# Two-layer adaLN transformer with four attention groups and context tokens

A Trainium2 kernel in raw Bass, and a series of changes to it. Each change is traced through the code, then its result is given.

`Plan` first lists the whole computation as steps and gives every step its buffer slots and cumulative semaphore counts. Five engine programs then walk the same step list. SP streams weight blocks through the three-slot `raw` ring, TensorE fills the PSUM banks `big`, `tb` and `ob`, and ScalarE and VectorE evacuate them and normalise, and with Pool split values into high and low halves for three-product matmuls. Within an attention step each unit is scored, exponentiated, transposed through `tb` into `pt` and multiplied by `vals`, with ScalarE's copies `LAG` units behind its exponentials. Order between engines comes only from `wait_ge` on counts such as `hi_done`, `lo_done`, `t_ready` and `ada_done`, and reused banks wait for the count stored in `big_free`, `t_free` or `o_free`.

## The inputs

The reference program's inputs, by name, type and shape:

~~~text
x: float32 [1, 512, 1024]
c: float32 [1, 1024]
ctx: float32 [1, 256, 1024]
c_ctx: float32 [1024]
w_ada: float32 [2, 1024, 6144]
b_ada: float32 [2, 6144]
norm_attn_g: float32 [2, 1024]
w_in: float32 [2, 1024, 2400]
na_rpb: float32 [2, 4, 15, 31]
mla_q_norm_g: float32 [2, 192]
mla_w_uq: float32 [2, 192, 384]
mla_kv_norm_g: float32 [2, 128]
mla_w_ukv: float32 [2, 128, 512]
swa_sink: float32 [2, 4]
diff_lambda: float32 [2, 4, 32]
diff_norm_g: float32 [2, 64]
w_out: float32 [2, 1024, 1024]
norm_mlp_g: float32 [2, 1024]
w_up: float32 [2, 1024, 4096]
w_down: float32 [2, 4096, 1024]
final_norm_g: float32 [1024]
~~~

## The kernel

This version passes the check below. Parts that the changes do not touch are left out, as marked.

~~~python
from contextlib import ExitStack
import numpy as np
import concourse.bass as bass
from concourse import mybir
P = 128
D = 1024
KT = D // P
S, C = 512, 256
TOK = S + C
DEPTH = 2
HEADS, DH = 4, 64
GRID_W = 64
NA_COLS = 16
QLORA, KVLORA, ROPE = 192, 128, 32
NCHUNK = 32
NQ = 4
CPQ = NCHUNK // NQ
NADA = 6 * KT
ACOLS = 512
AHC = 6 * D // ACOLS
AKB = D // (2 * P)
EPS = 1e-6
NEG = -1e30
LOWEST = -3.0e38
ROPE_BASE = 10000.0
LAM_INIT = [0.8 - 0.6 * float(np.exp(-0.3 * l)) for l in range(DEPTH)]
GROUPS = "ACBD"
TILES = {
# ... lines 29 to 32 left out
}
TILE0 = {"A": 0, "B": 6, "C": 9, "D": 13}
NIN = 19
MIX0 = {"A": 0, "B": 2, "C": 4, "D": 6}
SCALE = {"A": DH ** -0.5, "B": (DH + ROPE) ** -0.5, "C": DH ** -0.5, "D": (DH // 2) ** -0.5}
V_BADA, V_GATTN, V_GMLP, V_GQ, V_GKV, V_DNG, V_SINK, V_LAM = 0, 48, 56, 64, 66, 67, 68, 72
V_LEN = 72 + 128
M_ID, M_ONES, M_BONES, M_P64, M_P32, M_REP, M_RROT = range(7)
RAW, WR, ZR, PR = 3, 3, 3, 4
LAG = 3
F32 = mybir.dt.float32
F32R = mybir.dt.float32r
ALU = mybir.AluOpType
ACT = mybir.ActivationFunctionType
AXX = mybir.AxisListType.X
def segs(width):
    return [(0, S)] + ([(S, C)] if width > S else [])
class Step:
    def __init__(self, kind=None, acc=None, b=None, br=None, c=None, col=None, comps=None, done=None, first=None,
                 g=None, gin=None, h=None, hb=None, hi=None, hs=None, i=None, j=None, job=None, jobs=None, kt=None,
                 l=None, last=None, lo=None, loc=None, m=None, mix=None, mul=None, n=None, pieces=None, qlo=None,
# ... lines 54 to 111 left out
class Plan:
    def __init__(self):
        self.n = {}
        self.raw = []
        self.raw_free = []
        self.big_free = []
        self.t_free = []
        self.o_free = []
        self.z_free = [[] for _ in range(ZR)]
        self.nz = 0
        self.steps = []
        self.build()
    def tick(self, name):
        self.n[name] = self.n.get(name, 0) + 1
        return self.n[name]
    def add(self, kind, **kw):
        s = Step(kind=kind, **kw)
        self.steps.append(s)
        return s
    def big(self):
        self.big_free.append(None)
        return len(self.big_free) - 1, self.tick("big_ready")
    def tbank(self):
        self.t_free.append(None)
        return len(self.t_free) - 1, self.tick("t_ready")
    def wblock(self, name, l, idx):
        b = Step(i=self.tick("split_done"))
        b.source = (name, l, idx)
        return b
    def hilo(self):
        return self.tick("hi_done"), self.tick("lo_done")
    def ada(self, l, count, where, double=False):
        for _ in range(count):
            i = self.ada_next[l]
            if i >= AHC * AKB:
                return
            self.ada_next[l] += 1
            if not double:
                self.ada_sum()
            s = self.add("ada", l=l, i=i, j=i // AKB, kt=2 * (i % AKB))
            s.where, s.par = where, (s.j % 2 if double else 1)
            s.part = self.tick("ada_part")
            s.lo_before = self.n.get("lo_done", 0)
            if double:
                self.ada_sum()
            if i % AKB == AKB - 1:
                self.ada_pending = s
    def ada_sum(self):
        s, self.ada_pending = self.ada_pending, None
        if s is None:
            return
        tu, tr = self.tbank()
        done = self.tick("ada_done")
        self.t_free[tu] = ("ada_done", done)
        for t in range(ACOLS // P):
            self.ada_at[s.l, s.j * (ACOLS // P) + t] = done
        a = self.add("adasum", l=s.l, j=s.j, tu=tu, tr=tr, done=done)
        a.where, a.par, a.part = s.where, s.par, s.part
    def ssq(self, m, width):
        a = self.tick("sq_done")
        d = self.tick("acc_done") if m else None
        self.add("ssq", m=m, width=width, sq=a, acc=d).pool = False
    def stat(self, width):
        su, br = self.big()
        std = self.tick("std_done")
        self.big_free[su] = ("std_done", std)
        self.add("stat", width=width, su=su, br=br, std=std, acc=self.n["acc_done"])
        return std
    def norm(self, l, which, width, std):
        hs = []
        for _ in range(KT):
            if which == "final":
                hs.append(self.tick("y_done"))
            else:
                t = self.tick("t_done")
                hs.append((t, *self.hilo()))
        self.h_at = hs
        self.z_free = [[] for _ in range(ZR)]
        self.add("norm", l=l, which=which, width=width, std=std, hs=hs)
    def zslot(self):
        z = self.nz % ZR
        self.nz += 1
        w, self.z_free[z] = self.z_free[z], []
        return z, w
    def inproj(self, l, g, last):
        self.nz = 0
        self.gin += {"A": 0, "C": 2, "B": 3, "D": 0}[g]
# ... lines 199 to 386 left out
    def build(self):
        self.nu = 0
        self.gin = 0
        self.ada_next = [0] * DEPTH
        self.ada_at = {}
        self.ada_pending = None
        self.last_out = None
        for m in range(KT):
            self.ssq(m, TOK)
            self.steps[-1].after, self.steps[-1].pool = None, True
        std = self.stat(TOK)
        self.ada(0, 4 * AKB, "pb", double=True)
        self.ada_sum()
        for l in range(DEPTH):
            self.norm(l, "attn", TOK, std)
            st = None
            for g in GROUPS:
                self.inproj(l, g, st)
                st = self.attention(l, g)
            self.outproj(l, st)
            width = TOK if l < DEPTH - 1 else S
# ... lines 408 to 423 left out
        first_norm = [s for s in self.steps if s.kind == "norm"][0]
        first_norm.ahead = blocks[0:3]
        for b in blocks:
            b.before = blocks[b.i - 1 - WR].end if b.i > WR else 0
        for s in self.steps:
            if s.kind == "ada":
                s.n = len(self.raw)
                self.raw.append(("ada", s.l, s.i))
                self.raw_free.append(("ada_part", s.part))
            for b in s.ahead:
                b.n = len(self.raw)
                self.raw.append(b.source)
                self.raw_free.append(("split_done", b.i))
            s.loads = len(self.raw)
    def outproj(self, l, st):
        g = st.g
        width = TOK if l < DEPTH - 1 else S
        for hb in range(2):
            b = self.wblock("out", l, MIX0[g] + hb)
# ... lines 443 to 455 left out
def build_program(nc, xt, cvec, vecs, gfin, mats, rope, maskna, masksw, rpb, wuq, wukv,
# ... lines 457 to 460 left out
    with ExitStack() as ctx:
        def sb(name, shape, dt=F32):
            return ctx.enter_context(nc.sbuf_tensor(name, shape, dt))
# ... lines 464 to 488 left out
        MX, MX2, NM, L, ES, R, RL = range(7)
        big = [ctx.enter_context(nc.psum_tensor(f"big{i}", [P, 1024], F32)) for i in range(2)]
        tb = [ctx.enter_context(nc.psum_tensor(f"tb{i}", [P, 512], F32)) for i in range(2)]
        ob = [ctx.enter_context(nc.psum_tensor(f"ob{i}", [P, 512], F32)) for i in range(2)]
        def semaphore(name):
            return ctx.enter_context(nc.semaphore(name))
        acc_done = semaphore("acc_done")
        ada_done = semaphore("ada_done")
        ada_part = semaphore("ada_part")
        bias_done = semaphore("bias_done")
        big_ready = semaphore("big_ready")
        cexp_done = semaphore("cexp_done")
        cn_done = semaphore("cn_done")
        const_in = semaphore("const_in")
        diff_done = semaphore("diff_done")
        dve_step = semaphore("dve_step")
        exp_done = semaphore("exp_done")
        group_in = semaphore("group_in")
        half_done = semaphore("half_done")
        hi_done = semaphore("hi_done")
        hi_split = semaphore("hi_split")
        lam_dot = semaphore("lam_dot")
        lam_exp = semaphore("lam_exp")
        ln_done = semaphore("ln_done")
        lo_done = semaphore("lo_done")
        mix_done = semaphore("mix_done")
        mix_half = semaphore("mix_half")
        nmax_done = semaphore("nmax_done")
        o_ready = semaphore("o_ready")
        osum_done = semaphore("osum_done")
        pnorm_done = semaphore("pnorm_done")
        r_done = semaphore("r_done")
        relu_done = semaphore("relu_done")
        rope_done = semaphore("rope_done")
        silu_done = semaphore("silu_done")
        split_done = semaphore("split_done")
        sq_done = semaphore("sq_done")
        std_done = semaphore("std_done")
        t_done = semaphore("t_done")
        t_ready = semaphore("t_ready")
        u2_done = semaphore("u2_done")
        x_done = semaphore("x_done")
        x_in = semaphore("x_in")
        y_done = semaphore("y_done")
        z_done = semaphore("z_done")
        zeros_done = semaphore("zeros_done")
        raw_in = [semaphore(f"raw_in{i}") for i in range(RAW)]
        bias_in = [semaphore(f"bias_in{i}") for i in range(2)]
        out_done = [semaphore(f"out_done{i}") for i in range(PR)]
        sems = {"split_done": split_done, "t_ready": t_ready, "lo_done": lo_done, "z_done": z_done, "exp_done": exp_done,
                "bias_done": bias_done, "x_done": x_done, "relu_done": relu_done, "std_done": std_done,
                "rope_done": rope_done, "ada_done": ada_done, "ada_part": ada_part,
                "mix_done": mix_done}
        block = ctx.enter_context(nc.Block())
        def big_free(use):
            name, value = plan.big_free[use - 2]
            return sems[name], value
        def t_free(use):
            name, value = plan.t_free[use - 2]
            return sems[name], value
        def qk(slot, part):
            return arena[:, 2 * slot + part, :]
        vals = arena[:, 12:16, :].rearrange("p a b -> p (a b)").rearrange(
            "p (t h s d) -> p t h s d", t=6, h=HEADS, s=2)
        def ada_acc(s, v):
            k = 2 * s.par + v
            return pb[:, k, 0:ACOLS] if s.where == "pb" else gs[:, k * ACOLS:(k + 1) * ACOLS]
        def as32(ap):
            return ap.bitcast(F32)
# ... lines 558 to 562 left out
        def _(sp):
# ... lines 564 to 567 left out
            def blocks_until(n):
                nonlocal at
                while at < n:
                    name, l, idx = plan.raw[at]
                    if at >= RAW:
                        freed_by, value = plan.raw_free[at - RAW]
                        sp.wait_ge(sems[freed_by], value)
                    sp.dma_start(raw[:, at % RAW, :], dram[name][l, idx]).then_inc(raw_in[at % RAW], 16)
                    at += 1
            blocks_until(2)
            sp.dma_start(x[:, :, :], xt).then_inc(x_in, 16)
            for s in steps:
                blocks_until(s.loads)
                if s.kind == "in":
                    if s.first:
# ... lines 583 to 585 left out
                        if s.g == "A":
                            if s.l:
                                sp.wait_ge(ada_done, plan.ada_at[s.l, NADA - 1])
                            for h in range(2):
                                sp.dma_start(gs[:, h * 1024:(h + 1) * 1024], rpb[s.l, h]).then_inc(bias_in[h], 16)
# ... lines 591 to 597 left out
                if s.kind == "attn" and s.g == "A":
                    for h in range(2, HEADS):
                        sp.wait_ge(bias_done, max(u.bias[1] for u in s.units if u.h == h - 2 and u.biased))
                        sp.dma_start(gs[:, (h - 2) * 1024:(h - 1) * 1024], rpb[s.l, h]).then_inc(bias_in[h - 2], 16)
                if s.kind == "norm" and s.which == "final":
# ... lines 603 to 608 left out
        def _(pool):
            def split_lo(b):
                pool.wait_ge(hi_split, b.i)
                sl = (b.i - 1) % WR
                pool.tensor_tensor(w_lo[:, sl, :], raw[:, b.n % RAW, :], as32(w_hi[:, sl, :]), ALU.subtract).then_inc(split_done, 1)
            for s in steps:
                if s.kind == "ssq" and s.pool:
# ... lines 616 to 622 left out
                if s.kind == "attn" and s.g != "D":
                    width = TOK if s.l < DEPTH - 1 else S
                    if s.prev_out:
                        pool.wait_ge(big_ready, s.prev_out)
                    for t in range(2):
                        pool.wait_ge(osum_done, max(j.sum for j in s.jobs if j.h // 2 == t))
                        zz = z[:, t, 0:width]
                        pool.tensor_copy(mix_hi[:, t, 0:width], zz).then_inc(mix_half, 1)
                        pool.wait_ge(mix_half, s.mix[t])
                        pool.tensor_tensor(mix_lo[:, t, 0:width], zz, as32(mix_hi[:, t, 0:width]), ALU.subtract).then_inc(mix_done, 1)
        @block.scalar
        def _(act):
            def hi_copy(dst, src, value):
                act.activation(dst, src, ACT.Copy).then_inc(hi_done, 1)
            def rope_hi(s_hi, s_sum, src, slot, width):
                act.wait_ge(rope_done, s_sum)
                hi_copy(qk(slot, 0)[:, 0:width], src, s_hi)
            def rsqrt(dst, tmp, total, n, value):
                act.activation(tmp, total, ACT.Ln, bias=eps[:, :], scale=1.0 / n).then_inc(ln_done, 1)
                act.wait_ge(ln_done, value)
                act.activation(dst, tmp, ACT.Exp, scale=-0.5).then_inc(std_done, 1)
            def split_hi(b):
                act.wait_ge(raw_in[b.n % RAW], 16 * (b.n // RAW + 1))
                if b.before:
                    act.wait_ge(big_ready, b.before)
                act.activation(w_hi[:, (b.i - 1) % WR, :], raw[:, b.n % RAW, :], ACT.Copy).then_inc(hi_split, 1)
            act.wait_ge(const_in, 16 * 5)
            act.activation(amul[:, :, :], cv[:, :, :], ACT.Exp, scale=-1.0).then_inc(cexp_done, 1)
            act.wait_ge(x_in, 16)
            act.wait_ge(zeros_done, 2)
            for s in steps:
# ... lines 654 to 675 left out
                elif s.kind == "in":
# ... lines 677 to 680 left out
                    else:
                        for name, value in s.zwait:
                            act.wait_ge(sems[name], value)
                        act.activation(z[:, s.z, 0:s.width], src, ACT.Copy).then_inc(z_done, 1)
                elif s.kind == "vpost":
                    for p in s.pieces:
                        act.wait_ge(t_ready, p.tr)
                        src = tb[p.tu % 2][:, 0:p.n * P].rearrange("p (t h d) -> p t h d", t=p.n, h=2)
                        hi_copy(vals[:, p.kt:p.kt + p.n, 2 * s.slot:2 * s.slot + 2, 0, :], src, p.hi)
                elif s.kind == "rope":
                    rope_hi(s.hi, s.sum, z[:, s.z, 0:s.width], s.slot, s.width)
                elif s.kind == "bprep":
                    act.wait_ge(ada_done, s.ada_before)
                    act.wait_ge(z_done, s.zd)
                    act.activation(pb[:, 0, 0:s.wq], z[:, 0, 0:s.wq], ACT.Square).then_inc(sq_done, 1)
                    act.activation(pb[0:DH, 1, 0:s.wq], z[0:DH, 1, 0:s.wq], ACT.Square).then_inc(sq_done, 1)
                    act.activation(pb[:, 2, :], z[:, 2, :], ACT.Square).then_inc(sq_done, 1)
                    act.wait_ge(big_ready, s.ssq_q[1])
# ... lines 699 to 705 left out
                    act.wait_ge(big_ready, s.qr[1])
                    act.wait_ge(cn_done, s.cn[1])
                    act.activation(pb[:, 3, 0:s.wq], big[s.qr[0] % 2][:, 0:s.wq], ACT.Copy).then_inc(z_done, 1)
                    for t, (u, hl) in enumerate(s.k):
                        act.wait_ge(big_ready, u[1])
                        hi_copy(qk(3 + t, 0), big[u[0] % 2][:, 0:TOK], hl[0])
                    rope_hi(s.qhl[0], s.qrope, pb[:, 3, 0:s.wq], 2, s.wq)
                    for t, (u, hl) in enumerate(s.v):
                        act.wait_ge(t_ready, u[1])
                        hi_copy(vals[:, 2 * t:2 * t + 2, :, 0, :],
                                tb[u[0] % 2][:, :].rearrange("p (t h d) -> p t h d", t=2, h=HEADS), hl[0])
                elif s.kind == "attn":
                    sc = SCALE[s.g]
                    act.wait_ge(ada_done, s.ada_before)
                    if s.g == "D":
                        act.wait_ge(lam_dot, 2 * s.l + 2)
                        act.activation(lam[:, 2:4], lam[:, 0:2], ACT.Exp).then_inc(lam_exp, 1)
                    for i in range(len(s.units) + LAG + 1):
                        j = i - LAG - 1
                        if 0 <= j < len(s.units) and s.units[j].job.tiles[-1][0] == s.units[j].qt and s.units[j].last:
                            job = s.units[j].job
                            act.wait_ge(o_ready, job.ready)
                            if job.ou >= 2:
                                act.wait_ge(osum_done, plan.o_free[job.ou - 2])
                            act.activation(otmp[:, job.ou % 2, :], ob[job.ou % 2][DH:P, 0:2 * P], ACT.Copy).then_inc(half_done, 1)
                        j = i - LAG
                        if 0 <= j < len(s.units) and s.units[j].last:
                            u = s.units[j]
                            qc = (u.qt % 2) * P
                            k0 = s.jobs.index(u.job)
                            if k0:
                                act.wait_ge(o_ready, s.jobs[k0 - 1].ready)
                            for p in u.pieces[:1]:
                                act.wait_ge(t_ready, p.tr)
                                hi_copy(pt[:, 0, p.kt:p.kt + p.n, qc:qc + P],
                                        tb[p.tu % 2][:, 0:p.n * P].rearrange("p (t q) -> p t q", t=p.n), p.hi)
                        if i < len(s.units):
                            u = s.units[i]
                            c = col[:, u.un % 8, :]
                            pr = pb[:, u.un % PR, 0:u.w]
                            act.wait_ge(nmax_done, u.nm)
                            if i >= PR:
                                v = s.units[i - PR]
                                act.wait_ge(t_ready, (v if v.last else s.units[i - PR + 1]).pieces[-1].tr)
                            src = pr if u.biased else big[u.su % 2][:, S - u.wl:S + C]
                            ins = act.activation(pr, src, ACT.Exp, bias=c[:, NM:NM + 1], scale=sc, accum_out=c[:, L:L + 1])
                            if s.g == "C":
                                ins = act.activation(c[:, ES:ES + 1], vec[:, s.l, V_SINK + u.h:V_SINK + u.h + 1], ACT.Exp,
                                                     bias=c[:, NM:NM + 1])
                            ins.then_inc(exp_done, 1)
                        j = i - LAG
                        if 0 <= j < len(s.units) and s.units[j].last:
                            u = s.units[j]
                            qc = (u.qt % 2) * P
                            for p in u.pieces[1:]:
                                act.wait_ge(t_ready, p.tr)
                                hi_copy(pt[:, 0, p.kt:p.kt + p.n, qc:qc + P],
                                        tb[p.tu % 2][:, 0:p.n * P].rearrange("p (t q) -> p t q", t=p.n), p.hi)
                    if s.g == "D":
                        width = TOK if s.l < DEPTH - 1 else S
                        act.wait_ge(osum_done, s.end_sum)
                        for t, d in enumerate(s.dn):
                            act.activation(pb[:, t, 0:width], z[:, t, 0:width], ACT.Square).then_inc(sq_done, 1)
                        for t, d in enumerate(s.dn):
                            act.wait_ge(big_ready, d.br)
                            rsqrt(pb[:, t, 0:width], pb[:, t, 0:width], big[d.su % 2][:, 0:width], DH, d.std)
                        act.wait_ge(big_ready, s.prev_out)
                        for t, d in enumerate(s.dn):
                            act.wait_ge(cn_done, d.done)
                            act.activation(mix_hi[:, t, 0:width], z[:, t, 0:width], ACT.Copy).then_inc(mix_half, 1)
                elif s.kind == "up":
                    act.wait_ge(big_ready, s.br)
                    pa = pb[:, 2 * (s.c % 2), 0:s.width]
                    act.wait_ge(lo_done, s.lo - 2)
                    act.activation(pa, big[s.su % 2][:, 0:s.width], ACT.Relu).then_inc(relu_done, 1)
                    act.wait_ge(relu_done, s.relu)
                    act.activation(arena[:, s.c, 0:s.width], pa, ACT.Square).then_inc(hi_done, 1)
        @block.vector
        def _(dve):
            steps_done = [0]
            def link(ins):
                steps_done[0] += 1
                ins.then_inc(dve_step, 1)
                dve.wait_ge(dve_step, steps_done[0])
            def lo_sub(dst, src, hi, value, hi_value):
                dve.wait_ge(hi_done, hi_value)
                dve.tensor_tensor(dst, src, as32(hi), ALU.subtract).then_inc(lo_done, 1)
            def low(s, k):
                shift = 0 if s.which == "attn" else 3 * KT
                dve.wait_ge(hi_done, s.hs[k][1])
                for v, (c0, n) in enumerate(segs(s.width)):
                    ins = dve.scalar_tensor_tensor(out=h_lo[:, k, c0:c0 + n], in0=pb[:, k % PR, c0:c0 + n],
                                                   scalar=ada[:, s.l, shift + k, v:v + 1],
                                                   in1=as32(h_hi[:, k, c0:c0 + n]), op0=ALU.add, op1=ALU.subtract)
                ins.then_inc(lo_done, 1)
# ... lines 801 to 807 left out
            link(dve.reciprocal(amul[:, :, :], amul[:, :, :]))
            dve.tensor_tensor(cs[:, :, :], cv[:, :, :], amul[:, :, :], ALU.mult).then_inc(silu_done, 1)
            dve.wait_ge(silu_done, 1)
            n_bias = [0, 0]
            for s in steps:
# ... lines 813 to 818 left out
                elif s.kind == "ada":
                    dve.wait_ge(raw_in[s.n % RAW], 16 * (s.n // RAW + 1))
                    if s.kt:
                        dve.wait_ge(ada_part, s.part - 1)
# ... lines 823 to 825 left out
                        for v in range(2):
                            acc, w, scalar = ada_acc(s, v), raw[:, s.n % RAW, k * ACOLS:(k + 1) * ACOLS], cs[:, s.kt + k, v:v + 1]
                            if s.kt + k == 0:
                                ins = dve.tensor_scalar(acc, w, scalar, None, ALU.mult)
                            else:
                                ins = dve.scalar_tensor_tensor(out=acc, in0=w, scalar=scalar, in1=acc, op0=ALU.mult, op1=ALU.add)
                        if k == 0:
                            link(ins)
                    ins.then_inc(ada_part, 1)
                elif s.kind == "adasum":
                    j0, n = s.j * (ACOLS // P), ACOLS // P
                    dve.wait_ge(t_ready, s.tr)
                    dve.tensor_tensor(ada[:, s.l, j0:j0 + n, :], tb[s.tu % 2][:, 0:2 * n].rearrange("p (m v) -> p m v", v=2),
                                      vec[:, s.l, V_BADA + j0:V_BADA + j0 + n].unsqueeze(2).broadcast_to([P, n, 2]),
                                      ALU.add).then_inc(ada_done, 1)
                elif s.kind == "norm":
                    dve.wait_ge(std_done, s.std)
                    if s.which != "final":
                        base = 0 if s.which == "attn" else 3 * KT
                        gcol = V_GATTN if s.which == "attn" else V_GMLP
                        dve.wait_ge(ada_done, plan.ada_at[s.l, base + 2 * KT - 1])
                        link(dve.scalar_tensor_tensor(out=amul[:, :, :], in0=ada[:, s.l, base + KT:base + 2 * KT, :], scalar=1.0,
                                                      in1=vec[:, s.l, gcol:gcol + KT].unsqueeze(2).broadcast_to([P, KT, 2]),
                                                      op0=ALU.add, op1=ALU.mult))
                    for k in range(KT):
                        if s.which == "final":
                            if k >= PR:
                                dve.wait_ge(out_done[k % PR], 16)
                            dve.scalar_tensor_tensor(out=pb[:, k % PR, 0:S], in0=x[:, k, 0:S], scalar=gf[:, k:k + 1],
                                                          in1=z[:, 1, 0:S], op0=ALU.mult, op1=ALU.mult).then_inc(y_done, 1)
# ... lines 856 to 872 left out
                elif s.kind == "vpost":
                    for p in s.pieces:
                        dve.wait_ge(t_ready, p.tr)
                        src = tb[p.tu % 2][:, 0:p.n * P].rearrange("p (t h d) -> p t h d", t=p.n, h=2)
                        v = vals[:, p.kt:p.kt + p.n, 2 * s.slot:2 * s.slot + 2]
                        lo_sub(v[:, :, :, 1, :], src, v[:, :, :, 0, :], p.lo, p.hi)
                elif s.kind == "rope":
# ... lines 880 to 884 left out
                    dve.tensor_tensor(dve_tmp[0], zt[:, 0:S], rt[:, 0, :], ALU.mult)
                    dve.wait_ge(t_ready, s.tr)
                    ins = dve.tensor_tensor(dve_tmp[1], tb[s.tu % 2][:, 0:S], rt[:, 1, :], ALU.mult)
                    ins.then_inc(rope_done, 1)
# ... lines 889 to 892 left out
                elif s.kind == "bprep":
# ... lines 894 to 897 left out
                    dve.scalar_tensor_tensor(out=z[0:DH, 1, 0:s.wq], in0=z[0:DH, 1, 0:s.wq],
                                                  scalar=vec[0:DH, s.l, V_GQ + 1:V_GQ + 2], in1=pb[0:DH, 3, 0:s.wq],
                                                  op0=ALU.mult, op1=ALU.mult).then_inc(cn_done, 1)
                    dve.wait_ge(std_done, s.std[1])
                    dve.scalar_tensor_tensor(out=z[:, 2, :], in0=z[:, 2, :], scalar=vec[:, s.l, V_GKV:V_GKV + 1],
                                                  in1=pb[:, 0, :], op0=ALU.mult, op1=ALU.mult).then_inc(cn_done, 1)
                    dve.wait_ge(big_ready, s.rep[1])
                    dve.wait_ge(t_ready, s.krot[1])
                    rep = big[s.rep[0] % 2]
                    dve.tensor_tensor(pb[:, 1, 0:S], rep[:, 0:S], rt[:, 0, :], ALU.mult)
# ... lines 908 to 918 left out
                    dve.wait_ge(z_done, s.qz)
                    dve.wait_ge(t_ready, s.qrot[1])
                    dve.tensor_tensor(pb[:, 0, 0:S], pb[:, 3, 0:S], rt[:, 0, :], ALU.mult)
                    dve.tensor_tensor(pb[:, 2, 0:S], tb[s.qrot[0] % 2][:, 0:S], rt[:, 1, :], ALU.mult).then_inc(rope_done, 1)
                    dve.wait_ge(rope_done, s.qmul)
                    dve.tensor_tensor(pb[:, 3, 0:S], pb[:, 0, 0:S], pb[:, 2, 0:S], ALU.add).then_inc(rope_done, 1)
                    dve.wait_ge(rope_done, s.qrope)
                    lo_sub(qk(2, 1)[:, 0:s.wq], pb[:, 3, 0:s.wq], qk(2, 0)[:, 0:s.wq], s.qhl[1], s.qhl[0])
                    for t, (u, hl) in enumerate(s.v):
                        dve.wait_ge(t_ready, u[1])
                        v = vals[:, 2 * t:2 * t + 2]
                        lo_sub(v[:, :, :, 1, :], tb[u[0] % 2][:, :].rearrange("p (t h d) -> p t h d", t=2, h=HEADS),
                               v[:, :, :, 0, :], hl[1], hl[0])
                elif s.kind == "attn":
# ... lines 933 to 944 left out
                    for i in range(len(s.units) + LAG + 1):
                        if i < len(s.units):
                            u = s.units[i]
                            c = col[:, u.un % 8, :]
                            if u.biased:
# ... lines 950 to 964 left out
                                if i >= PR:
                                    dve.wait_ge(t_ready, s.units[i - PR].pieces[-1].tr)
                                dve.wait_ge(big_ready, u.br)
                                pr = pb[:, u.un % PR, :]
# ... lines 969 to 1060 left out
        def _(pe):
            def mm(dst, lhs, rhs, start, stop):
                return pe.matmul(dst, lhs, rhs, start=start, stop=stop)
# ... lines 1064 to 1077 left out
            def dense(dst, wsl, act_hi, act_lo, ks, wcols, width, need=None):
                n = len(ks)
                for i, k in enumerate(ks):
                    if need is not None:
                        pe.wait_ge(lo_done, need[i])
                    wc = wcols(k)
                    for p, (w, a) in enumerate(((w_hi, act_hi), (w_hi, act_lo), (w_lo, act_hi))):
                        for c0, m in segs(width):
                            ins = mm(dst[:, c0:c0 + m], w[:, wsl, wc:wc + P], a(k)[:, c0:c0 + m],
                                     i == 0 and p == 0, i == n - 1 and p == 2)
                return ins
            def plain(dst, terms, width):
                for c0, m in segs(width):
                    for i, (w, a) in enumerate(terms):
                        ins = mm(dst[:, c0:c0 + m], w, a[:, c0:c0 + m], i == 0, i == len(terms) - 1)
                return ins
            def mat(i):
                return mt[:, i, :]
            def b_prep(s):
# ... lines 1097 to 1100 left out
                if s.ssq_q[0] >= 2:
                    pe.wait_ge(*big_free(s.ssq_q[0]))
                plain(big[s.ssq_q[0] % 2], [(mat(M_ONES), pb[:, 0, :]), (mat(M_ONES)[0:DH], pb[0:DH, 1, :])], s.wq).then_inc(big_ready, 1)
                pe.wait_ge(sq_done, s.sq[2])
                if s.ssq_kv[0] >= 2:
# ... lines 1106 to 1111 left out
                if s.krot[0] >= 2:
                    pe.wait_ge(*t_free(s.krot[0]))
                plain(tb[s.krot[0] % 2], [(mat(M_RROT)[r], z[r, 1, :])], S).then_inc(t_ready, 1)
                pe.wait_ge(cn_done, s.cn[0])
                for t, u in enumerate([s.q[0][0], s.q[1][0], s.qr]):
                    if u[0] >= 2:
                        pe.wait_ge(*big_free(u[0]))
                    c = slice(t * P, (t + 1) * P)
                    plain(big[u[0] % 2], [(uq[:, 0, c], z[:, 0, :]), (uq[0:DH, 1, c], z[0:DH, 1, :])], s.wq).then_inc(big_ready, 1)
                pe.wait_ge(cn_done, s.cn[1])
                for t, (u, _) in enumerate(s.k):
                    if u[0] >= 2:
# ... lines 1124 to 1126 left out
                if s.qrot[0] >= 2:
                    pe.wait_ge(*t_free(s.qrot[0]))
                plain(tb[s.qrot[0] % 2], [(mat(M_P32), pb[:, 3, :])], S).then_inc(t_ready, 1)
                for t, (u, _) in enumerate(s.v):
                    if u[0] >= 2:
                        pe.wait_ge(*t_free(u[0]))
                    for j in range(2):
                        c = (2 * t + j) * P
                        ins = mm(tb[u[0] % 2][:, j * 256:(j + 1) * 256], z[:, 2, c:c + P], ukv[:, 256:512], True, True)
                    ins.then_inc(t_ready, 1)
            def operands(g, h, t):
                if g == "A":
                    return [(h // 2, 2 + h // 2, slice(DH * (h % 2), DH * (h % 2) + DH))]
                if g == "C":
                    return [(h % 2, 2, slice(DH * (h // 2), DH * (h // 2) + DH))]
                if g == "B":
                    return [(h // 2, 3 + h // 2, slice(DH * (h % 2), DH * (h % 2) + DH)),
                            (2, 5, slice(ROPE * h, ROPE * h + ROPE))]
                c = 2 * h + t
                return [(c // 4, 2 + c // 4, slice(32 * (c % 4), 32 * (c % 4) + 32))]
            def transposes(u, pieces):
                if u.df:
                    pe.wait_ge(diff_done, u.df)
                else:
                    pe.wait_ge(pnorm_done, u.pn)
                for p in pieces:
                    if p.tu >= 2:
                        pe.wait_ge(*t_free(p.tu))
                    for n in range(p.n):
                        c = p.col + n * P
                        ins = pe.transpose(tb[p.tu % 2][:, n * P:(n + 1) * P], pb[:, u.un % PR, c:c + P], mat(M_ID))
                    ins.then_inc(t_ready, 1)
            def values(s, u):
                job = u.job
                pe.wait_ge(lo_done, u.pieces[-1].lo)
                if job.ou >= 2:
                    pe.wait_ge(osum_done, plan.o_free[job.ou - 2])
                hv = job.h // 2 if s.g == "C" else job.h
                kts = [4, 5] + sorted({k for _, loc in job.tiles for k in loc})
                for n, kt in enumerate(kts):
                    cols = [qt % 2 for qt, loc in job.tiles if kt >= 4 or kt in loc]
                    c = slice(cols[0] * P, (cols[-1] + 1) * P)
                    for part in range(2):
                        ins = mm(ob[job.ou % 2][:, c], vals[:, kt, hv, :, :].rearrange("p s d -> p (s d)"),
                                 pt[:, part, kt, c], n == 0 and part == 0, n == len(kts) - 1 and part == 1)
                ins.then_inc(o_ready, 1)
            def attn(s):
                pe.wait_ge(lo_done, s.qlo)
# ... lines 1175 to 1196 left out
                if s.g == "D":
                    for t, d in enumerate(s.dn):
                        width = TOK if s.l < DEPTH - 1 else S
                        pe.wait_ge(sq_done, d.sq)
                        if d.su >= 2:
                            pe.wait_ge(*big_free(d.su))
                        plain(big[d.su % 2], [(mat(M_BONES), pb[:, t, :])], width).then_inc(big_ready, 1)
            pe.wait_ge(const_in, 16 * 5)
            for s in steps:
                if s.kind == "adasum":
                    pe.wait_ge(ada_part, s.part)
                    if s.tu >= 2:
                        pe.wait_ge(*t_free(s.tu))
                    for m in range(ACOLS // P):
                        for v in range(2):
                            ins = mm(tb[s.tu % 2][:, 2 * m + v:2 * m + v + 1], ada_acc(s, v)[:, m * P:(m + 1) * P],
                                     mat(M_ONES)[:, 0:1], True, True)
                    ins.then_inc(t_ready, 1)
                elif s.paired:
                    continue
# ... lines 1217 to 1230 left out
                elif s.kind == "vpost":
                    pe.wait_ge(z_done, s.zd)
                    for p in s.pieces:
                        if p.tu >= 2:
                            pe.wait_ge(*t_free(p.tu))
                        for j in range(p.n):
                            kt = p.kt + j
                            ins = pe.transpose(tb[p.tu % 2][:, j * P:(j + 1) * P], z[:, s.z, kt * P:(kt + 1) * P], mat(M_ID))
                        ins.then_inc(t_ready, 1)
                elif s.kind == "rope":
                    pe.wait_ge(z_done, s.zd)
                    if s.tu >= 2:
                        pe.wait_ge(*t_free(s.tu))
                    plain(tb[s.tu % 2], [(mat(M_P64 if s.g == "C" else M_P32), z[:, s.z, :])], S).then_inc(t_ready, 1)
                elif s.kind == "bprep":
                    b_prep(s)
# ... lines 1247 to 1271 left out
def _matrices():
# ... lines 1273 to 1276 left out
    def rot(n):
        r = np.zeros((n, n), np.float32)
        for d in range(n // 2):
            r[d + n // 2, d] = -1.0
            r[d, d + n // 2] = 1.0
        return r
    m[:, M_P64] = np.kron(np.eye(2), rot(64))
    m[:, M_P32] = np.kron(np.eye(4), rot(32))
    m[DH:DH + ROPE, M_REP] = np.tile(np.eye(ROPE), (1, HEADS))
    m[DH:DH + ROPE, M_RROT] = np.tile(rot(ROPE), (1, HEADS))
    return m
def _rope_table(dim):
    nf = dim // 4
    freqs = (np.float32(ROPE_BASE) ** (-np.arange(nf, dtype=np.float32) / np.float32(nf))).astype(np.float32)
    t = np.arange(S)
    row, column = (t // GRID_W).astype(np.float32), (t % GRID_W).astype(np.float32)
    ang = np.concatenate([row[:, None] * freqs, column[:, None] * freqs], axis=1).astype(np.float32)
    f = np.arange(P) % (dim // 2)
    return np.stack([np.cos(ang)[:, f].T, np.sin(ang)[:, f].T], axis=1).astype(np.float32)
def _column_mask():
    qc = np.arange(P) % GRID_W
    c0 = np.clip(qc - NA_COLS // 2, 0, GRID_W - NA_COLS)[:, None]
    kc = np.arange(GRID_W)[None, :]
    return np.where((kc >= c0) & (kc < c0 + NA_COLS), 0.0, NEG).astype(np.float32)
def _window_mask():
    q, k = np.arange(P)[:, None], np.arange(P)[None, :]
    return np.concatenate([np.where(k >= q, 0.0, NEG), np.zeros((P, P)), np.where(k <= q, 0.0, NEG)], axis=1).astype(np.float32)
def _cols(v):
    return v.reshape(-1, P).T
# ... lines 1306 to 1318 left out
def _w_in_blocks(w):
    a, b, c, d = 0, 768, 1120, 1632
    order = list(range(a, a + 768))
    order += list(range(b, b + QLORA)) + list(range(b + 320, b + 352)) + [-1] * 32 + list(range(b + QLORA, b + 320))
    for h in (0, 2, 1, 3):
        order += list(range(c + DH * h, c + DH * (h + 1)))
    order += list(range(c + 256, c + 512)) + list(range(d, d + 768))
    padded = np.concatenate([w, np.zeros_like(w[:, :, :1])], axis=2)
    return np.ascontiguousarray(
        padded[:, :, order].reshape(DEPTH, KT, P, NIN, P).transpose(0, 3, 2, 1, 4)).reshape(DEPTH, NIN, P, D)
def _blocks(w, n):
    return np.ascontiguousarray(w.reshape(DEPTH, KT, P, n, P).transpose(0, 3, 2, 1, 4)).reshape(DEPTH, n, P, D)
def _rpb_windows(rpb):
    qc, kc = np.arange(GRID_W)[:, None], np.arange(GRID_W)[None, :]
    dc = np.clip(kc - qc + NA_COLS - 1, 0, 2 * NA_COLS - 2)
    win = rpb[:, :, :, dc].transpose(0, 1, 3, 2, 4)
    pad = np.zeros_like(win[:, :, :, :1])
    both = np.stack([np.concatenate([win, pad], axis=3), np.concatenate([pad, win], axis=3)], axis=2)
    return np.ascontiguousarray(both).reshape(DEPTH, HEADS, P, 1024)
def kernel(x, c, ctx, c_ctx, w_ada, b_ada, norm_attn_g, w_in, na_rpb, mla_q_norm_g, mla_w_uq, mla_kv_norm_g, mla_w_ukv,
# ... lines 1339 to 1374 left out
    args = {k: nc.dram_tensor(k + "_dram", v.shape, F32, kind="ExternalInput").ap() for k, v in arrays.items()}
    out = nc.dram_tensor("out_dram", (P, KT, S), F32, kind="ExternalOutput").ap()
# ... lines 1377 to 1381 left out
~~~

## The check

Each version is built for the chip and then run in the instruction-level simulator with its race detector on. The run must end, and the outputs must be finite and agree with the reference within bounds. A version can fail by a data race (a PSUM bank conflict among them), a semaphore race, a deadlock, NaN or inf, wrong values, a read of memory that it has not written, or a refusal by the build. The simulator fills memory that was never written with NaN and refuses most reads of bytes that still belong to an earlier tile.

## Change 1, to the kernel above

~~~diff
--- before.py
+++ after.py
@@ -149,7 +149,7 @@
             if not double:
                 self.ada_sum()
             s = self.add("ada", l=l, i=i, j=i // AKB, kt=2 * (i % AKB))
-            s.where, s.par = where, (s.j % 2 if double else 1)
+            s.where, s.par = where, (s.j // 2 % 2 if double else 1)
             s.part = self.tick("ada_part")
             s.lo_before = self.n.get("lo_done", 0)
             if double:
@@ -395,7 +395,19 @@
             self.ssq(m, TOK)
             self.steps[-1].after, self.steps[-1].pool = None, True
         std = self.stat(TOK)
-        self.ada(0, 4 * AKB, "pb", double=True)
+        for pair in range(2):
+            for kb in range(AKB):
+                self.ada(0, 1, "pb", double=True)
+                if kb == 0:
+                    tu, tr = self.tbank()
+                s = self.add("adamm", l=0, j=2 * pair + 1, i=(2 * pair + 1) * AKB + kb, kt=2 * kb, tu=tu, tr=tr)
+                s.last = kb == AKB - 1
+                s.freed = ("t_ready", tr) if s.last else ("ada_mm", self.tick("ada_mm"))
+            s.done = self.tick("ada_done")
+            self.t_free[tu] = ("ada_done", s.done)
+            for t in range(ACOLS // P):
+                self.ada_at[0, s.j * (ACOLS // P) + t] = s.done
+            self.ada_next[0] += AKB
         self.ada_sum()
         for l in range(DEPTH):
             self.norm(l, "attn", TOK, std)
@@ -430,6 +442,10 @@
                 s.n = len(self.raw)
                 self.raw.append(("ada", s.l, s.i))
                 self.raw_free.append(("ada_part", s.part))
+            if s.kind == "adamm":
+                s.n = len(self.raw)
+                self.raw.append(("ada", s.l, s.i))
+                self.raw_free.append(s.freed)
             for b in s.ahead:
                 b.n = len(self.raw)
                 self.raw.append(b.source)
@@ -495,6 +511,7 @@
         acc_done = semaphore("acc_done")
         ada_done = semaphore("ada_done")
         ada_part = semaphore("ada_part")
+        ada_mm = semaphore("ada_mm")
         bias_done = semaphore("bias_done")
         big_ready = semaphore("big_ready")
         cexp_done = semaphore("cexp_done")
@@ -538,6 +555,7 @@
         sems = {"split_done": split_done, "t_ready": t_ready, "lo_done": lo_done, "z_done": z_done, "exp_done": exp_done,
                 "bias_done": bias_done, "x_done": x_done, "relu_done": relu_done, "std_done": std_done,
                 "rope_done": rope_done, "ada_done": ada_done, "ada_part": ada_part,
+                "ada_mm": ada_mm,
                 "mix_done": mix_done}
         block = ctx.enter_context(nc.Block())
         def big_free(use):
@@ -832,7 +850,7 @@
                         if k == 0:
                             link(ins)
                     ins.then_inc(ada_part, 1)
-                elif s.kind == "adasum":
+                elif s.kind == "adasum" or s.kind == "adamm" and s.last:
                     j0, n = s.j * (ACOLS // P), ACOLS // P
                     dve.wait_ge(t_ready, s.tr)
                     dve.tensor_tensor(ada[:, s.l, j0:j0 + n, :], tb[s.tu % 2][:, 0:2 * n].rearrange("p (m v) -> p m v", v=2),
@@ -1203,7 +1221,22 @@
                         plain(big[d.su % 2], [(mat(M_BONES), pb[:, t, :])], width).then_inc(big_ready, 1)
             pe.wait_ge(const_in, 16 * 5)
             for s in steps:
-                if s.kind == "adasum":
+                if s.kind == "adamm":
+                    pe.wait_ge(raw_in[s.n % RAW], 16 * (s.n // RAW + 1))
+                    if s.kt == 0:
+                        pe.wait_ge(silu_done, 1)
+                        if s.tu >= 2:
+                            pe.wait_ge(*t_free(s.tu))
+                    for k in range(2):
+                        for m in range(ACOLS // P):
+                            c = k * ACOLS + m * P
+                            ins = mm(tb[s.tu % 2][:, 2 * m:2 * m + 2], raw[:, s.n % RAW, c:c + P], cs[:, s.kt + k, :],
+                                     c == s.kt == 0, s.kt + k == KT - 1 and m == ACOLS // P - 1)
+                    if s.last:
+                        ins.then_inc(t_ready, 1)
+                    else:
+                        ins.then_inc(ada_mm, 1)
+                elif s.kind == "adasum":
                     pe.wait_ge(ada_part, s.part)
                     if s.tu >= 2:
                         pe.wait_ge(*t_free(s.tu))
~~~

The odd-numbered first four adaLN column groups are now computed by TensorE matmuls from `raw` and `cs` into a `tb` bank, while the even ones stay on VectorE. Two things are to be checked: whether one start flag per `tb` bank lets all eight columns accumulate correctly, and whether the `ada_done` value awaited in `norm` covers every `ada` column it reads.

Each `tb` tile is `[P, 512]` F32, one 2 KiB bank. An `adamm` group issues 32 matmuls, eight for each two-column slice, and `c == s.kt == 0` is true only for the first. That start clears the written-bits of the whole bank on all four quadrants. The first product of every other slice overwrites and the next seven add, so all eight columns are complete.

`ada_done` is ticked in this order: group 1 gets 1, group 0 gets 2, group 3 gets 3, and group 2, summed by the closing `self.ada_sum()`, gets 4. A group holds `ACOLS // P` = 4 columns, so `plan.ada_at[s.l, base + 2 * KT - 1]` is column 15 of group 3, value 3.

`norm` reads `ada[:, s.l, base + KT:base + 2 * KT, :]`, columns 8 to 15, and columns 8 to 11 belong to group 2. VectorE issues that add just before, yet the Trainium skill ("VectorE: DVE Perf Modes") states that issue order does not make a same-engine read-after-write safe. The wait at 3 leaves the read of `ada` racing with the write.

Verdict: it fails with a data race.

Result: the version failed with a data race.

~~~text
RaceCondition: Single-core race (core 0)
READ(ada) without proper synchronization with prior op WRITE(ada) which is DVE instruction #42, but this READ is only synchronized with DVE instructions through #41.
Prior Instruction I-4099 : DVE TensorTensor wait:S[t_ready]>=4 out=[dt.float32@ada_set+16:[[192, 128], [1, 8]]] in=[dt.float32@tb1_set:[[512, 128], [1, 8]], dt.float32@vec_set+8:[[400, 128], [1, 4], [0, 2]]] op=AluOpType.add  update:S[ada_done]++1
[cut]
~~~

## Change 2, to the kernel above

~~~diff
--- before.py
+++ after.py
@@ -757,7 +757,10 @@
                         if 0 <= j < len(s.units) and s.units[j].last:
                             u = s.units[j]
                             qc = (u.qt % 2) * P
-                            for p in u.pieces[1:]:
+                            k0 = s.jobs.index(u.job)
+                            if k0:
+                                act.wait_ge(o_ready, s.jobs[k0 - 1].ready)
+                            for p in u.pieces:
                                 act.wait_ge(t_ready, p.tr)
                                 hi_copy(pt[:, 0, p.kt:p.kt + p.n, qc:qc + P],
                                         tb[p.tu % 2][:, 0:p.n * P].rearrange("p (t q) -> p t q", t=p.n), p.hi)
@@ -769,10 +772,6 @@
                         for t, d in enumerate(s.dn):
                             act.wait_ge(big_ready, d.br)
                             rsqrt(pb[:, t, 0:width], pb[:, t, 0:width], big[d.su % 2][:, 0:width], DH, d.std)
-                        act.wait_ge(big_ready, s.prev_out)
-                        for t, d in enumerate(s.dn):
-                            act.wait_ge(cn_done, d.done)
-                            act.activation(mix_hi[:, t, 0:width], z[:, t, 0:width], ACT.Copy).then_inc(mix_half, 1)
                 elif s.kind == "up":
                     act.wait_ge(big_ready, s.br)
                     pa = pb[:, 2 * (s.c % 2), 0:s.width]
~~~

The later `hi_copy` loop in ScalarE's attention branch now runs over all of `u.pieces` behind an `o_ready` wait, and group D's copies into `mix_hi` are removed. Two things are to be checked: whether `hi_done` rises exactly once per value that `Plan` assigns to a piece, and whether group D's `mix_hi` is still written and `mix_half` still reaches its planned counts.

ScalarE's block ahead of the exponential is untouched and still copies `u.pieces[:1]`. The later loop now takes `u.pieces`, so piece 0 is copied twice and a unit of n pieces raises `hi_done` n + 1 times, against one `p.hi` per piece. The first copy of group A's unit 0 already releases `lo_sub` on VectorE, which reads the same `tb` bank and the high half in `pt`. ScalarE issues its exponential and then reads that bank again. Its `o_ready` wait is skipped because `k0` is 0, its `t_ready` count is already met, and it waits on no `lo_done`. The Trainium skill ("PSUM — Partial Sum Buffer") counts read against read in one bank and quadrant as a collision; here both cover 128 partitions with nothing ordering them.

The deleted group D lines made two `mix_hi` copies and two `mix_half` increments. Pool's copies stand under `s.g != "D"` and do not replace them, which is a second fault. `GROUPS` is `"ACBD"`, so group A meets the bank conflict first.

Verdict: it fails with a data race.

Result: the version failed with a data race.

~~~text
PsumBankConflict: PSUM bank conflict (core 0): Activation READ(tb0) and the earlier DVE READ(tb0) both use PSUM bank 4, partitions 0-31, and nothing orders them: the earlier instruction is DVE instruction #175 and engine Activation is only synchronized with DVE instructions through #174. Two engines may not access one 2048-byte PSUM bank within the same 32-partition quadrant at the same time, reads included and whether or not their bytes overlap (here partitions 0-127 on DVE and 0-127 on Activation): the bank is one single-ported RAM per partition and the hardware does not arbitrate. On trn2 the NEFF runs to completion and NRT reports TRAINIUM_NC_ERROR_TYPE_PSUM_COLLISION (NRT_EXEC_COMPLETED_WITH_ERR, code 1004), a colliding read can return corrupted data and a colliding Activation or DVE write is mostly dropped; measured for every pairing of a PE write, an Activation read or write and a DVE read or write in one block, clean across quadrants and across banks. Order the two with a semaphore wait, or put them on different banks. (neuron-cc's scheduler fences such pairs, in a pass concourse does not run; Tile serializes the accesses to each PSUM bank.)
[cut]
~~~

## Change 3, to the kernel above

~~~diff
--- before.py
+++ after.py
@@ -721,24 +721,6 @@
                         act.wait_ge(lam_dot, 2 * s.l + 2)
                         act.activation(lam[:, 2:4], lam[:, 0:2], ACT.Exp).then_inc(lam_exp, 1)
                     for i in range(len(s.units) + LAG + 1):
-                        j = i - LAG - 1
-                        if 0 <= j < len(s.units) and s.units[j].job.tiles[-1][0] == s.units[j].qt and s.units[j].last:
-                            job = s.units[j].job
-                            act.wait_ge(o_ready, job.ready)
-                            if job.ou >= 2:
-                                act.wait_ge(osum_done, plan.o_free[job.ou - 2])
-                            act.activation(otmp[:, job.ou % 2, :], ob[job.ou % 2][DH:P, 0:2 * P], ACT.Copy).then_inc(half_done, 1)
-                        j = i - LAG
-                        if 0 <= j < len(s.units) and s.units[j].last:
-                            u = s.units[j]
-                            qc = (u.qt % 2) * P
-                            k0 = s.jobs.index(u.job)
-                            if k0:
-                                act.wait_ge(o_ready, s.jobs[k0 - 1].ready)
-                            for p in u.pieces[:1]:
-                                act.wait_ge(t_ready, p.tr)
-                                hi_copy(pt[:, 0, p.kt:p.kt + p.n, qc:qc + P],
-                                        tb[p.tu % 2][:, 0:p.n * P].rearrange("p (t q) -> p t q", t=p.n), p.hi)
                         if i < len(s.units):
                             u = s.units[i]
                             c = col[:, u.un % 8, :]
@@ -753,6 +735,13 @@
                                 ins = act.activation(c[:, ES:ES + 1], vec[:, s.l, V_SINK + u.h:V_SINK + u.h + 1], ACT.Exp,
                                                      bias=c[:, NM:NM + 1])
                             ins.then_inc(exp_done, 1)
+                        j = i - LAG - 1
+                        if 0 <= j < len(s.units) and s.units[j].job.tiles[-1][0] == s.units[j].qt and s.units[j].last:
+                            job = s.units[j].job
+                            act.wait_ge(o_ready, job.ready)
+                            if job.ou >= 2:
+                                act.wait_ge(osum_done, plan.o_free[job.ou - 2])
+                            act.activation(otmp[:, job.ou % 2, :], ob[job.ou % 2][DH:P, 0:2 * P], ACT.Copy).then_inc(half_done, 1)
                         j = i - LAG
                         if 0 <= j < len(s.units) and s.units[j].last:
                             u = s.units[j]
~~~

ScalarE's attention loop now issues the `otmp` copy after the unit's exponential, and the earlier block with the `o_ready` wait and the `u.pieces[:1]` copy is removed. Two things are to be checked: whether `values` has finished reading `pt` for one job before the next job's copies overwrite it, and whether every piece is copied into `pt` and counted in `hi_done`.

The moved block, with `j = i - LAG - 1`, waits `o_ready` for `job.ready` when unit j closes its job. It stands ahead of unit j + 1's copies in the same iteration of ScalarE's loop. `o_ready` is raised by the last matmul of `values`, so ScalarE's next copies into `pt[:, 0]` come after those reads. The first place holds.

The deleted loop was ScalarE's copy of `u.pieces[:1]`, and the loop that stays begins at `u.pieces[1:]`. One `tb` bank holds 512 / 128 = 4 key tiles, so four local tiles and context tiles 4 and 5 need two pieces. Iteration 3 handles unit 0: ScalarE copies piece 1 and adds one to `hi_done`.

`hi_done` is a bare count, so that increment supplies the value that piece 0's `lo_sub` awaits. Both pieces sit in different `tb` banks, so piece 1 needs nothing from piece 0. VectorE passes its wait and reads `as32(hi)`, piece 0's part of `pt[:, 0]`, which its copy no longer fills. The read meets unwritten memory.

Verdict: it reads memory that it has not written, or goes out of bounds.

Result: the version read memory that it had not written, or went out of bounds.

~~~text
RuntimeError: Attempt to read data for sbuf tensor pt (id: 10) accessed memory that's uninitialized
~~~

## Change 4, to the kernel above

~~~diff
--- before.py
+++ after.py
@@ -149,7 +149,7 @@
             if not double:
                 self.ada_sum()
             s = self.add("ada", l=l, i=i, j=i // AKB, kt=2 * (i % AKB))
-            s.where, s.par = where, (s.j % 2 if double else 1)
+            s.where, s.par = where, (s.j // 2 % 2 if double else 1)
             s.part = self.tick("ada_part")
             s.lo_before = self.n.get("lo_done", 0)
             if double:
@@ -395,7 +395,19 @@
             self.ssq(m, TOK)
             self.steps[-1].after, self.steps[-1].pool = None, True
         std = self.stat(TOK)
-        self.ada(0, 4 * AKB, "pb", double=True)
+        for pair in range(2):
+            for kb in range(AKB):
+                self.ada(0, 1, "pb", double=True)
+                if kb == 0:
+                    tu, tr = self.tbank()
+                s = self.add("adamm", l=0, j=2 * pair + 1, i=(2 * pair + 1) * AKB + kb, kt=2 * kb, tu=tu, tr=tr)
+                s.last = kb == AKB - 1
+                s.freed = ("t_ready", tr) if s.last else ("ada_mm", self.tick("ada_mm"))
+            s.done = self.tick("ada_done")
+            self.t_free[tu] = ("ada_done", s.done)
+            for t in range(ACOLS // P):
+                self.ada_at[0, s.j * (ACOLS // P) + t] = s.done
+            self.ada_next[0] += AKB
         self.ada_sum()
         for l in range(DEPTH):
             self.norm(l, "attn", TOK, std)
@@ -430,6 +442,10 @@
                 s.n = len(self.raw)
                 self.raw.append(("ada", s.l, s.i))
                 self.raw_free.append(("ada_part", s.part))
+            if s.kind == "adamm":
+                s.n = len(self.raw)
+                self.raw.append(("ada", s.l, s.i))
+                self.raw_free.append(s.freed)
             for b in s.ahead:
                 b.n = len(self.raw)
                 self.raw.append(b.source)
@@ -495,6 +511,7 @@
         acc_done = semaphore("acc_done")
         ada_done = semaphore("ada_done")
         ada_part = semaphore("ada_part")
+        ada_mm = semaphore("ada_mm")
         bias_done = semaphore("bias_done")
         big_ready = semaphore("big_ready")
         cexp_done = semaphore("cexp_done")
@@ -538,6 +555,7 @@
         sems = {"split_done": split_done, "t_ready": t_ready, "lo_done": lo_done, "z_done": z_done, "exp_done": exp_done,
                 "bias_done": bias_done, "x_done": x_done, "relu_done": relu_done, "std_done": std_done,
                 "rope_done": rope_done, "ada_done": ada_done, "ada_part": ada_part,
+                "ada_mm": ada_mm,
                 "mix_done": mix_done}
         block = ctx.enter_context(nc.Block())
         def big_free(use):
@@ -832,7 +850,7 @@
                         if k == 0:
                             link(ins)
                     ins.then_inc(ada_part, 1)
-                elif s.kind == "adasum":
+                elif s.kind == "adasum" or s.kind == "adamm" and s.last:
                     j0, n = s.j * (ACOLS // P), ACOLS // P
                     dve.wait_ge(t_ready, s.tr)
                     dve.tensor_tensor(ada[:, s.l, j0:j0 + n, :], tb[s.tu % 2][:, 0:2 * n].rearrange("p (m v) -> p m v", v=2),
@@ -843,7 +861,7 @@
                     if s.which != "final":
                         base = 0 if s.which == "attn" else 3 * KT
                         gcol = V_GATTN if s.which == "attn" else V_GMLP
-                        dve.wait_ge(ada_done, plan.ada_at[s.l, base + 2 * KT - 1])
+                        dve.wait_ge(ada_done, max(plan.ada_at[s.l, base + j] for j in range(2 * KT)))
                         link(dve.scalar_tensor_tensor(out=amul[:, :, :], in0=ada[:, s.l, base + KT:base + 2 * KT, :], scalar=1.0,
                                                       in1=vec[:, s.l, gcol:gcol + KT].unsqueeze(2).broadcast_to([P, KT, 2]),
                                                       op0=ALU.add, op1=ALU.mult))
@@ -1203,7 +1221,22 @@
                         plain(big[d.su % 2], [(mat(M_BONES), pb[:, t, :])], width).then_inc(big_ready, 1)
             pe.wait_ge(const_in, 16 * 5)
             for s in steps:
-                if s.kind == "adasum":
+                if s.kind == "adamm":
+                    pe.wait_ge(raw_in[s.n % RAW], 16 * (s.n // RAW + 1))
+                    if s.kt == 0:
+                        pe.wait_ge(silu_done, 1)
+                        if s.tu >= 2:
+                            pe.wait_ge(*t_free(s.tu))
+                    for k in range(2):
+                        for m in range(ACOLS // P):
+                            c = k * ACOLS + m * P
+                            ins = mm(tb[s.tu % 2][:, 2 * m:2 * m + 2], raw[:, s.n % RAW, c:c + P], cs[:, s.kt + k, :],
+                                     c == s.kt == 0, s.kt + k == KT - 1 and m == ACOLS // P - 1)
+                    if s.last:
+                        ins.then_inc(t_ready, 1)
+                    else:
+                        ins.then_inc(ada_mm, 1)
+                elif s.kind == "adasum":
                     pe.wait_ge(ada_part, s.part)
                     if s.tu >= 2:
                         pe.wait_ge(*t_free(s.tu))
~~~

The odd-numbered first four adaLN column groups move to TensorE matmuls accumulating in a `tb` bank, and `norm` waits for the largest `ada_done` value among its columns. Two things are to be checked: whether that wait covers every `ada` column `norm` reads and is reachable, and whether the single start flag in the `adamm` matmuls gives every `tb` column its full sum.

`ada_done` is ticked 1 for group 1, 2 for group 0, 3 for group 3 and 4 for group 2, four columns each. `norm` on layer 0 reads columns 8 to 15 for `amul`, and `low` reads 0 to 7; the `max` over columns 0 to 15 is 4. VectorE issues all four adds before that step, and their `t_ready` counts 1 to 4 follow TensorE's step order, so 4 is reached. Later groups are summed in ascending order, so there the maximum is the last column's value. `s.j // 2 % 2` gives groups 0 and 2 separate `pb` pairs, so neither overwrites the other before `adasum`.

Each `adamm` group issues 32 matmuls, eight per two-column slice. Only `kt` 0, `k` 0, `m` 0 starts. By the Trainium skill ("PSUM — Partial Sum Buffer") it clears the bits of the full 2 KiB bank, so each other slice overwrites once and adds seven times. The groups use `tu` 0 and 2, bank 0, while the `adasum` steps use 1 and 3, bank 1. Reuse of bank 0 waits `ada_done` 1. Every column is complete.

Verdict: it passes the check.

Result: the version passed the check.

## Change 5, on top of change 4

~~~diff
--- before.py
+++ after.py
@@ -39,7 +39,7 @@
 V_LEN = 72 + 128
 M_ID, M_ONES, M_BONES, M_P64, M_P32, M_REP, M_RROT = range(7)
 RAW, WR, ZR, PR = 3, 3, 3, 4
-LAG = 3
+LAG = 2
 F32 = mybir.dt.float32
 F32R = mybir.dt.float32r
 ALU = mybir.AluOpType
@@ -149,7 +149,7 @@
             if not double:
                 self.ada_sum()
             s = self.add("ada", l=l, i=i, j=i // AKB, kt=2 * (i % AKB))
-            s.where, s.par = where, (s.j // 2 % 2 if double else 1)
+            s.where, s.par = where, (s.j % 2 if double else 1)
             s.part = self.tick("ada_part")
             s.lo_before = self.n.get("lo_done", 0)
             if double:
~~~

`LAG` is lowered from 3 to 2, and the accumulator pair of a doubled `ada` step is again chosen by `s.j % 2`. Two things are to be checked: whether the engines' attention loops, at the shorter lag, can satisfy all their waits without a cycle, and whether the `pb` accumulators of one column group are read by `adasum` before the next group overwrites them.

With `LAG = 2`, ScalarE's iteration i copies unit i - 2 and closes the job of unit i - 3. Its exponential waits `nmax_done` for unit i and `t_ready` for unit i - 4 or i - 3, whose copies it issued in earlier iterations. ScalarE asks for nothing behind an exponential it has yet to issue, and these loops run only in `attn` steps, after the opening `ada` steps and the first `norm`.

VectorE accumulates groups 0 and 2. The version it starts from gave them `par` 0 and 1; `s.j % 2` gives 0 to both, so `ada_acc` returns `pb[:, 0]` and `pb[:, 1]` each time. With `double` set, `ada` adds its step before calling `self.ada_sum()`, so group 2's first step precedes group 0's `adasum`.

That step, raw block 8, waits `raw_in[2]` at 48; `s.kt` is 0, so the `ada_part` wait is skipped. Its `tensor_scalar` overwrites `pb[:, 0]`. TensorE's `adasum` needs `ada_part` 4 and reads the same bytes, reporting `t_ready` 2, which VectorE awaits only in the following step. The write and the read of `pb` are unordered.

Verdict: it fails with a data race.

Result: the version failed with a data race.

~~~text
RaceCondition: Single-core race (core 0)
WRITE(pb) without proper synchronization with prior op READ(pb) which is PE instruction #35, but this WRITE is only synchronized with PE instructions through #34.
Prior Instruction I-9395 :  PE Matmult wait:S[ada_part]>=4 out=[dt.float32@tb1_set:[[512, 128], [1, 1]]] in=[dt.float32@mt_set+128:[[896, 128], [1, 1]], dt.float32@pb_set:[[3072, 128], [1, 128]]] start_tensor_calc=True stop_tensor_calc=True tile_size=(128, 128) tile_position=(0, 0) 
[cut]
~~~
